# A change to a kernel

A Trainium2 kernel in raw Bass. Each change is traced through the code before it is run; then its result is given, and at the end why.

## The inputs

From the reference program:

~~~python
D_MODEL = 1024
BATCH = 1
SEQ = 256
DEPTH = 2
DEC_BATCH = 8
DEC_SEQ = 4
PAST_LEN = 2048
PAGE_SIZE = 128
N_A_LAYERS = DEPTH // 2
N_B_LAYERS = DEPTH - N_A_LAYERS
N_DENSE = (DEPTH + 1) // 2
N_MOE = DEPTH // 2
CONV_CH = D_MODEL
CONV_W = 31
HEAD_DIM = 64
N_HEADS = D_MODEL // HEAD_DIM
N_KV_HEADS = 4
GROUP = N_HEADS // N_KV_HEADS
WINDOW = 128
BLOCK = WINDOW
NUM_BUCKETS = 32
MAX_DISTANCE = 128
D_FF = 2816
N_EXPERTS = 8
TOP_K = 2
D_FF_EXPERT = 3584
EPS = 1e-6
kernel_name = 'yoco_conformer_swa_sink_moe_step'
_drawn_inputs = setup_inputs
def setup_inputs(seed: int = 0) -> dict:
    key = jax.random.key(seed)
    ks = iter(jax.random.split(key, 40))
    def nrm(shape, scale):
        return jax.random.normal(next(ks), shape, jnp.float32) * scale
    def gain(shape):
        return 1.0 + nrm(shape, 0.02)
    HD = N_HEADS * HEAD_DIM
    return {
        'x_prompt': nrm((BATCH, SEQ, D_MODEL), 1.0),
        'x_sample': nrm((DEC_BATCH, DEC_SEQ, D_MODEL), 1.0),
        'state_conv': nrm((N_A_LAYERS, DEC_BATCH, CONV_W - 1, CONV_CH), 0.5),
        'cache_k_win': nrm((DEC_BATCH, WINDOW, N_KV_HEADS, HEAD_DIM), 1.0),
        'cache_v_win': nrm((DEC_BATCH, WINDOW, N_KV_HEADS, HEAD_DIM), 1.0),
        'g_conv_norm': gain((N_A_LAYERS, D_MODEL)),
        'w_pw1': nrm((N_A_LAYERS, D_MODEL, 2 * CONV_CH), D_MODEL ** -0.5),
        'b_pw1': nrm((N_A_LAYERS, 2 * CONV_CH), 0.02),
        'w_dw': nrm((N_A_LAYERS, CONV_W, CONV_CH), CONV_W ** -0.5),
        'b_dw': nrm((N_A_LAYERS, CONV_CH), 0.02),
        'g_ln': gain((N_A_LAYERS, CONV_CH)),
        'b_ln': nrm((N_A_LAYERS, CONV_CH), 0.02),
        'w_pw2': nrm((N_A_LAYERS, CONV_CH, D_MODEL), CONV_CH ** -0.5),
        'b_pw2': nrm((N_A_LAYERS, D_MODEL), 0.02),
        'g_kv_norm': gain((D_MODEL,)),
        'w_kv': nrm((D_MODEL, 2 * N_KV_HEADS * HEAD_DIM), D_MODEL ** -0.5),
        'g_k_norm': gain((HEAD_DIM,)),
        'g_attn_norm': gain((N_B_LAYERS, D_MODEL)),
        'w_q': nrm((N_B_LAYERS, D_MODEL, HD), D_MODEL ** -0.5),
        'g_q_norm': gain((N_B_LAYERS, HEAD_DIM)),
        'sinks': nrm((N_B_LAYERS, N_HEADS), 1.0),
        'w_o': nrm((N_B_LAYERS, HD, D_MODEL), HD ** -0.5),
        'rel_bias': nrm((NUM_BUCKETS, N_HEADS), 0.5),
        'g_ffn_norm': gain((N_DENSE, D_MODEL)),
        'w_gate': nrm((N_DENSE, D_MODEL, D_FF), D_MODEL ** -0.5),
        'w_up': nrm((N_DENSE, D_MODEL, D_FF), D_MODEL ** -0.5),
        'w_down': nrm((N_DENSE, D_FF, D_MODEL), D_FF ** -0.5),
        'g_moe_norm': gain((N_MOE, D_MODEL)),
        'w_router': nrm((N_MOE, D_MODEL, N_EXPERTS), D_MODEL ** -0.5),
        'w_e_gate': nrm((N_MOE, N_EXPERTS, D_MODEL, D_FF_EXPERT), D_MODEL ** -0.5),
        'w_e_up': nrm((N_MOE, N_EXPERTS, D_MODEL, D_FF_EXPERT), D_MODEL ** -0.5),
        'w_e_down': nrm((N_MOE, N_EXPERTS, D_FF_EXPERT, D_MODEL), D_FF_EXPERT ** -0.5),
    }
def setup_inputs(seed=0):
    import zlib
    import numpy as np
    out = dict(_drawn_inputs(seed))
    spreads = {}
    factors = {'g_kv_norm': 8.09,
     'g_attn_norm': 27.073,
     'g_q_norm': 35.761,
     'sinks': 18.446,
     'g_ffn_norm': 3.633,
     'b_ln': 2.754,
     'g_moe_norm': 8.0}
    for name, (base, spread) in spreads.items():
        noise = np.random.default_rng([zlib.crc32(name.encode()), seed]).standard_normal(out[name].shape)
        drawn = base * np.exp(spread * noise) if base else spread * noise
        out[name] = __import__('jax').numpy.asarray(drawn.astype(out[name].dtype))
    for name, factor in factors.items():
        out[name] = (out[name] * factor).astype(out[name].dtype)
    return out
~~~

## The kernel

This version passes the check below. Parts that the changes do not touch are left out, as marked.

~~~python
from contextlib import ExitStack
import numpy as np
import concourse.bass as bass
from concourse import mybir
F32 = mybir.dt.float32
F32R = mybir.dt.float32r
I32 = mybir.dt.int32
ALU = mybir.AluOpType
ACT = mybir.ActivationFunctionType
AX = mybir.AxisListType
P = 128
D = 1024
KT_D = D // P
SEQ, NB, DS = 256, 8, 4
NS = NB * DS
T = SEQ + NS
TT = [(0, 128), (128, 128), (256, NS)]
CW = 31
HD, NH, NKV, GR = 64, 16, 4, 4
WIN = 128
FF, FE, NE, TOP_K = 2816, 3584, 8, 2
# ... lines 22 to 27 left out
CH = 256
NCH = FE // CH
UPE = 3 * NCH
LAND, RING = 6, 4
# ... lines 32 to 39 stand in the diff
CONV_BEHIND = {3: 0, 5: 1, 7: 2}
TAPS_BEHIND = [9, 3, 3, 33, 3, 33, 3]
TAPS = 8
FILL = 5
GROUPS = [range(a, min(a + TAPS, CW)) for a in range(0, CW, TAPS)]
# ... lines 45 to 73 left out
RLEN = 384
def build(nc, io):
    with ExitStack() as ctx:
        def sb(name, shape, dt=F32, stack=ctx):
            return stack.enter_context(nc.sbuf_tensor(name, shape, dt))
        def sem(name):
            return ctx.enter_context(nc.semaphore(name))
        bank = [ctx.enter_context(nc.psum_tensor(f"bank{i}", [P, 512], F32)) for i in range(8)]
# ... lines 82 to 85 left out
        X = sb("X", [P, KT_D, T])
# ... lines 87 to 94 left out
        def phase(*tensors):
            phases[0] += 1
            with ExitStack() as stack:
                return [sb(f"{n}_{phases[0]}", s, dt, stack) for n, s, dt in tensors]
# ... lines 99 to 114 left out
        bias, S, pT, SS, bias_o = phase(
            *attn, ("bias", [P, 2, GR, 2 * P], F32), ("S", [P, 2, GR * 2 * P], F32),
            ("pT", [P, 2, 512], F32), ("SS", [P, 4, WIN + NS], F32), ("bias_o", [P, 4, NB, DS], F32))[8:]
        P3 = phase(("H_hi", [P, KT_D, T], F32R), ("heads_done", [P, GR, T], F32), ("P3", [P, GR, T], F32))[2]
        raw_flat = raw[:].rearrange("p a t -> p (a t)")
        QZ = raw_flat[:, 0:16 * 64].rearrange("p (n b r) -> p n b r", n=2, b=NB)
        bias_c = raw_flat[:, 1024:1024 + WIN]
        bias_n = small[:, 0, 28:28 + DS]
        r_tok = small[:, 1, 28:31]
        pTc = sq[:].rearrange("p a t -> p (a t)")[:, 0:512]
# ... lines 125 to 141 stand in the diff
            return vec[:, a:a + n]
        def c(name):
            return con[:, CON[name][0]:CON[name][1]]
        ident = c("ident")
        router = vec[:, VEC["router"][0]:VEC["router"][1]].rearrange("p (k e) -> p k e", k=KT_D)
        landed = [sem(f"landed{i}") for i in range(LAND)]
        hi_done = sem("hi_done")
        split = sem("split")
        used = sem("used")
        d_hi_done = sem("d_hi_done")
        d_split = sem("d_split")
        d_used = sem("d_used")
        in_vec, in_con, in_rel, in_state = (sem(n) for n in ("in_vec", "in_con", "in_rel", "in_state"))
        in_x = [sem(f"in_x{i}") for i in range(4)]
        sq_ready, sq_summed, sd_ready, rr_ready = (sem(n) for n in
                                                   ("sq_ready", "sq_summed", "sd_ready", "rr_ready"))
        raw_ready, h_hi_ready = sem("raw_ready"), sem("h_hi_ready")
        h_ready = [sem("h_ready_even"), sem("h_ready_odd")]
        dve_seq = sem("dve_seq")
        rel_sum, rb_ready, rb_stored = sem("rel_sum"), sem("rb_ready"), sem("rb_stored")
        sig_ready, u_ready, up_zero = sem("sig_ready"), sem("u_ready"), sem("up_zero")
        diag_ready, diag_used, cv_done, cp_ready = (sem(n) for n in ("diag_ready", "diag_used", "cv_done", "cp_ready"))
        in_dw, cs_ready = (sem(n) for n in ("in_dw", "cs_ready"))
        c_ready, mean_ready, xc_ready, ln_ready = (
            sem(n) for n in ("c_ready", "mean_ready", "xc_ready", "ln_ready"))
        pw2_done, x_conv = sem("pw2_done"), sem("x_conv")
        g_scaled, silu_ready, a_raw, a_hi_ready, a_ready = (
            sem(n) for n in ("g_scaled", "silu_ready", "a_raw", "a_hi_ready", "a_ready"))
        down_done, x_ffn = sem("down_done"), sem("x_ffn")
        kq_done, kq_sq, kq_ms, kq_sd, kq_ready = (
            sem(n) for n in ("kq_done", "kq_sq", "kq_ms", "kq_sd", "kq_ready"))
        v_done, v_ready, in_kc, in_vc = sem("v_done"), sem("v_ready"), sem("in_kc"), sem("in_vc")
        in_bias = [sem("in_bias0"), sem("in_bias1")]
        sc_done, s_ready, nm_ready, es_arg, p_ready, pn_ready = (
            sem(n) for n in ("sc_done", "s_ready", "nm_ready", "es_arg", "p_ready", "pn_ready"))
        pT_done, pT_ready, pv_done, o_hi_ready, o_ready = (
            sem(n) for n in ("pT_done", "pT_ready", "pv_done", "o_hi_ready", "o_ready"))
        kq_copied = sem("kq_copied")
        qz_zero, kq_scaled, rt_done, rt_ready = (sem(n) for n in ("qz_zero", "kq_scaled", "rt_done", "rt_ready"))
        qz_ready, kc_ready, in_bias_s = sem("qz_ready"), sem("kc_ready"), sem("in_bias_s")
        wo_done, x_attn = sem("wo_done"), sem("x_attn")
# ... lines 183 to 198 stand in the diff
        for _step in STEPS:
            TURNS.append(TURNS[-1] + (2 if _step is None else _step[1] + 1))
        owner = [i for i in range(len(STEPS)) for _ in range(TURNS[i + 1] - TURNS[i])]
        OUT_STEPS = [i for i, _step in enumerate(STEPS) if _step is None or _step[0] % 2 == 1]
        FIRST_UNITS = [(0, 0), (0, 1), (1, 0), (1, 1)]
        def sample_out(rows, ng, i):
            return bank[6][rows, 256 * ng:256 * ng + 256].rearrange("p (b i g t) -> p i g b t", b=NB, i=2, g=GR)[:, i]
        def sample_rows(dst, rows, ng):
            return dst[rows, GR * ng:GR * ng + GR, SEQ:T].rearrange("p g (b t) -> p g b t", b=NB)
# ... lines 208 to 213 left out
                return P3[:, :, 0:w]
            return S[:, P_HOME[s], 0:GR * w].rearrange("p (g s) -> p g s", g=GR)
        def toeplitz(head, n_heads, rows, first, cols):
# ... lines 217 to 223 stand in the diff
            for i in range(4):
                sp.dma_start(X[:, 2 * i:2 * i + 2, :], io["x"][:, 2 * i:2 * i + 2, :]).then_inc(in_x[i], 16)
            for n in range(DENSE):
                if n >= LAND:
                    sp.wait_ge(split, n - LAND + 1)
# ... lines 229 to 231 left out
                sp.dma_start(land[n % LAND][:, 0:cols], io["w_dense"][n, :, 0:cols]).then_inc(landed[n % LAND], 16)
            def expert_pass(first_trip):
                with sp.Fori(0, NE) as e:
                    trip = sp.snap(first_trip + e)
                    for u in range(UPE):
                        ch, j = divmod(u, 3)
                        if u < LAND:
                            sp.wait_ge(split, DENSE - LAND + 1 + u)
                        if j < 2:
                            sp.wait_ge(split, trip * (2 * NCH) + (DENSE + 2 * (ch - 2) + j + 1))
                        else:
                            sp.wait_ge(d_split, trip * NCH + (ch + 1))
                        slot = (DENSE + u) % LAND
                        sp.dma_start(land[slot][:], io["w_expert"][bass.ds(e, 1), u, :, :].rearrange(
                            "a p n -> (a p) n")).then_inc(landed[slot], 16)
            expert_pass(0)
            sp.wait_ge(route_ready, 1)
            passes = sp.value_load(trips[0:1, 0:1], min_val=1, max_val=PASSES)
            with sp.If(passes > 1):
# ... lines 251 to 260 stand in the diff
        def _(pe):
            def mm3(out, w, x, start, stop):
                pe.matmul(out, w[0], x[0], start=start, stop=False)
# ... lines 264 to 290 left out
            def conv(m):
# ... lines 292 to 296 left out
                for g, taps in enumerate(GROUPS):
                    pe.wait_ge(diag_ready, CW * m + taps[-1] + 1)
# ... lines 299 to 303 left out
                pe.sem_inc(cv_done, 1)
# ... lines 305 to 333 left out
            for d in range(KT_D):
# ... lines 335 to 343 left out
                if d % 2:
                    pe.wait_ge(pw2_done, d + 1)
                    pe.sem_inc(used, 1)
# ... lines 347 to 435 left out
            def scores(s):
# ... lines 437 to 440 left out
                if STEPS[s] is None:
                    pe.wait_ge(qz_ready, 1)
                    for b in range(NB):
                        pair, half = divmod(b, 2)
# ... lines 445 to 466 left out
            def turn_probs(s):
# ... lines 468 to 472 left out
                for m in range(TURNS[s], TURNS[s + 1]):
# ... lines 474 to 476 left out
                    for g in range(GR):
                        out = bank[4 + m % 2][:, P * g:P * g + P]
                        if STEPS[s] is None:
                            src = SS[:, g, 0:WIN] if kb == 0 else SS[:, g, WIN:WIN + NS]
# ... lines 481 to 520 left out
            def route_sums(k):
                pe.wait_ge(sq_ready, KT_D * 4 + k + 1)
                pe.wait_ge(hm_ready, k + 1)
                if k == 0:
                    pe.wait_ge(pick_zero, 1)
# ... lines 526 to 533 left out
                if k == KT_D - 1:
                    pe.matmul(STAT[:, 0:32], ident, pick[:, 0, 0:32], start=False, stop=True).then_inc(lg_done, 1)
# ... lines 536 to 543 left out
            for d in range(KT_D):
# ... lines 545 to 551 left out
                if d % 2:
                    pe.wait_ge(wo_done, d + 1)
                    pe.sem_inc(used, 1)
                if d >= 2:
                    route_sums(d - 2)
                    to_tokens(d - 2)
            pe.wait_ge(kv_stored, 80)
            pe.sem_inc(d_used, 2)
            for k in (KT_D - 2, KT_D - 1):
# ... lines 561 to 566 stand in the diff
                for j in range(i + 1):
                    m = TT[j][1]
                    pe.matmul(STAT[0:nt, 32 + NE * i:32 + NE * i + NE], (c("before") if j == i else c("ones"))[0:m, 0:nt],
                              sel[0:m, j, :], start=(j == 0), stop=(j == i))
            for j in range(3):
                m = TT[j][1]
                last = pe.matmul(STAT[:, 64:64 + NE], c("ones")[0:m, :], sel[0:m, j, :], start=(j == 0), stop=(j == 2))
            last.then_inc(pos_done, 1)
            def gather(trip, h):
                pe.wait_ge(xt_ready, 16 * (trip + 1))
                for k in range(4):
                    last = pe.transpose(bank[4 + h][:, P * k:P * k + P], xt[:, (4 * h + k) * P:(4 * h + k + 1) * P], ident)
                last.then_inc(gathered, 1)
            def slot_rows(out):
                for j, (t0, nt) in enumerate(TT):
# ... lines 582 to 591 stand in the diff
            keep_busy(bank[1], 6)
            gather(0, 0)
# ... lines 594 to 608 stand in the diff
                for k in range(4):
                    kk = 4 * h + k
                    last = mm3(bank[ch % 2][:, :], (xe_hi[:, kk * P:kk * P + P], xe_lo[:, kk * P:kk * P + P]),
# ... lines 612 to 617 stand in the diff
            gate_up(0, 0, 1)
            with pe.Fori(0, n_trips) as trip:
                def turn(ch):
                    pe.wait_ge(he_ready, trip * NCH + ch + 1)
                    for k in range(2):
                        last = pe.transpose(bank[6][:, P * k:P * k + P], he[:, P * k:P * k + P], ident)
                    last.then_inc(heT_done, 1)
                def down(ch):
                    pe.wait_ge(heT_ready, trip * NCH + ch + 1)
                    if ch == 0:
                        pe.wait_ge(oe_ready, trip * 2 + 2)
# ... lines 629 to 635 left out
                    last.then_inc(d_used, 1)
                for ch in range(NCH):
# ... lines 638 to 641 left out
                    else:
                        with pe.If(trip < n_trips - 1):
                            pe.wait_ge(xe_ready, trip * 2 + 3)
                            gate_up(trip, NCH, 0)
                        turn(ch)
                        with pe.If(trip < n_trips - 1):
# ... lines 648 to 668 stand in the diff
            act.dma_start(vec[:], io["vec"]).then_inc(in_vec, 16)
            n_hi = 0
            def hi_to(m):
                nonlocal n_hi
                while n_hi < min(m, DENSE):
# ... lines 674 to 678 left out
                    act.copy(w_hi[n % RING][:, 0:cols], land[n % LAND][:, 0:cols]).then_inc(hi_done, 1)
                    n_hi += 1
            def square(q, src, k):
                if KT_D * q + k >= 2:
                    act.wait_ge(sq_summed, KT_D * q + k - 1)
                act.activation(sq[:, k % 2, :], src[:, k, :], ACT.Square).then_inc(sq_ready, 1)
# ... lines 685 to 687 left out
            def h_hi(a, k, dst):
                m = h_number(a, k)
                act.wait_ge(raw_ready, m + 1)
                act.copy(dst[:, k, :], raw[:, m % RAW, :]).then_inc(h_hi_ready, 1)
# ... lines 692 to 700 left out
            def diagonals(m, g):
                if m >= 1:
                    act.wait_ge(diag_used, len(GROUPS) * (m - 1) + g + 1)
                for w in GROUPS[g]:
                    act.activation(diag[:, g, w - GROUPS[g][0], :], ident, ACT.Identity,
                                   scale=w_dw[:, PE_CHANNELS[m], w:w + 1]).then_inc(diag_ready, 1)
# ... lines 707 to 777 left out
            def head_square(i):
                src = K[:, i, :] if i < 2 else Q[:, i - 2, :]
# ... lines 780 to 846 left out
            for s in range(len(STEPS)):
# ... lines 848 to 851 left out
                for m in range(TURNS[s], TURNS[s + 1]):
# ... lines 853 to 855 left out
                    if STEPS[s] is not None:
                        act.copy(pT[:, m % 2, :], bank[4 + m % 2][:, :]).then_inc(pT_ready, 1)
                    elif m == TURNS[s]:
                        act.copy(pTc, bank[4 + m % 2][:, :]).then_inc(pT_ready, 1)
                    else:
                        act.copy(pTn, bank[4 + m % 2][0:NS, :]).then_inc(pT_ready, 1)
                if s == 0:
                    act.wait_ge(kq_ready, 2 + KT_D)
                    per_head = P * RLEN
                    for two in range(2):
                        for dst, first, cols in ((bias_c, P - 1, WIN), (bias_n, 2 * P - 1, DS)):
                            act.dma_start(dst[64 * two:64 * two + 64, :],
                                          bass.AP(tensor=io["rel_rows"].tensor, offset=first,
                                                  ap=[[per_head, NH], [RLEN - 1, DS], [1, cols]])).then_inc(in_bias_s, 16)
            o_hi(len(STEPS) - 1)
            def expert_hi(trip, ch, j):
                u = 3 * ch + j
                act.wait_ge(landed[(DENSE + u) % LAND], trip * (16 * UPE // LAND) + 16 * ((DENSE + u) // LAND + 1))
                if j < 2:
                    n = DENSE + 2 * ch + j
                    act.wait_ge(used, trip * (2 * NCH) + n - RING + 1)
                    act.copy(w_hi[n % RING][:], land[(DENSE + u) % LAND][:]).then_inc(hi_done, 1)
                else:
                    act.wait_ge(d_used, trip * NCH + ch + 1)
                    act.copy(d_hi[ch % 2][:], land[(DENSE + u) % LAND][:]).then_inc(d_hi_done, 1)
            def h_tok(h):
# ... lines 882 to 884 left out
                if h == 1:
                    act.wait_ge(rt_inverse, 1)
                for i, (t0, nt) in enumerate(TT):
                    if h == 0:
                        act.copy(H_tok[0:nt, i, 0:512], bank[4 + i][0:nt, :]).then_inc(htok_ready, 1)
                    else:
                        act.activation(H_tok[0:nt, i, 512:1024], bank[4 + i][0:nt, :], ACT.Identity,
                                       scale=rt[0:nt, i:i + 1]).then_inc(htok_ready, 1)
# ... lines 893 to 900 left out
            act.activation(rt[:], STAT[:, 0:3], ACT.Sqrt, bias=c("eps")).then_inc(sd_ready, 1)
            act.wait_ge(lg_ready, 1)
            act.activation(lg[:, 2], lg[:, 3], ACT.Exp).then_inc(ex_ready, 1)
            h_tok(1)
            act.wait_ge(htok_scaled, 3)
# ... lines 906 to 913 stand in the diff
            def xe_split(first, h):
                act.wait_ge(gathered, first + h + 1)
                act.copy(xe_hi[:, 512 * h:512 * h + 512], bank[4 + h][:, :]).then_inc(xe_hi_ready, 1)
# ... lines 917 to 920 left out
            xe_split(0, 1)
            silu(0, 0)
            with act.Fori(0, n_trips) as trip:
# ... lines 924 to 933 stand in the diff
                        with act.If(trip < n_trips - 1):
                            xe_split((trip + 1) * 2, 0)
                            xe_split((trip + 1) * 2, 1)
                            expert_hi(trip, NCH, 1)
                            expert_hi(trip, NCH + 1, 0)
                    if ch + 2 == NCH:
                        with act.If(trip < n_trips - 1):
                            expert_hi(trip, NCH, 0)
                    act.wait_ge(heT_done, trip * NCH + ch + 1)
                    act.wait_ge(d_used, trip * NCH + ch + 2)
                    act.copy(heT_hi[:], bank[6][:, 0:CH]).then_inc(heT_hi_ready, 1)
# ... lines 945 to 947 left out
                    elif ch + 1 == NCH:
                        with act.If(trip < n_trips - 1):
                            expert_hi(trip, NCH + 1, 1)
                            silu(trip, NCH)
# ... lines 952 to 960 stand in the diff
        def _(dve):
            count = [0]
            def seq(ins):
                count[0] += 1
                ins.then_inc(dve_seq, 1)
                dve.wait_ge(dve_seq, count[0])
            n_lo = 0
            def lo_to(m):
                nonlocal n_lo
                while n_lo < min(m, DENSE):
# ... lines 971 to 973 left out
                    dve.tensor_tensor(w_lo[n % RING][:, 0:cols], land[n % LAND][:, 0:cols],
                                      w_hi[n % RING][:, 0:cols].bitcast(F32), ALU.subtract).then_inc(split, 1)
# ... lines 976 to 980 left out
            def h_lo_odd(a, k, hi, lo):
                m = h_number(a, k)
                dve.wait_ge(h_hi_ready, m + 1)
                dve.tensor_tensor(lo[:, k, :], raw[:, m % RAW, :], hi[:, k, :].bitcast(F32),
                                  ALU.subtract).then_inc(h_ready[1], 1)
            def gained(a, gain, k):
                m = h_number(a, k)
                dve.wait_ge(h_ready[m % 2], m // 2 - 1)
                dve.tensor_scalar(raw[:, m % RAW, :], X[:, k, :], v(gain, k), None, ALU.mult).then_inc(raw_ready, 1)
            dve.memset(Up[:, :, 0:CW - 1], 0.0).then_inc(up_zero, 1)
# ... lines 991 to 995 left out
            for k in range(KT_D):
# ... lines 997 to 999 left out
                dve.scalar_tensor_tensor(out=raw[:, m % RAW, :], in0=X[:, k, :], scalar=v("g_conv", k), in1=rr[:],
                                         op0=ALU.mult, op1=ALU.mult).then_inc(raw_ready, 1)
# ... lines 1002 to 1006 left out
            def tap(j, w):
# ... lines 1008 to 1016 left out
                else:
                    dve.wait_ge(dve_seq, tap_done[w % 2])
                    ins = dve.scalar_tensor_tensor(out=acc, in0=x, scalar=w_dw[:, j, w:w + 1], in1=acc,
# ... lines 1020 to 1023 left out
                if w == CW - 1:
                    dve.wait_ge(dve_seq, count[0])
                    dve.tensor_tensor(C[:, j, 0:SEQ], C[:, j, 0:SEQ], odd[:], ALU.add).then_inc(c_ready, 1)
            def sample_conv(j):
                out = C[:, j, SEQ:T]
                first = Us[:, j, :, 0:1]
# ... lines 1030 to 1035 left out
                dve.tensor_scalar(out, out, v("b_dw", j), None, ALU.add).then_inc(cs_ready, 1)
# ... lines 1037 to 1138 left out
            dve.tensor_copy(KC[:, :, :, WIN:WIN + DS],
                            K[:, :, SEQ:T].rearrange("p n (b t) -> p n b t", b=NB)).then_inc(kc_ready, 1)
# ... lines 1141 to 1144 left out
            def soft_args(s):
                sm = small[:, s % 2, :]
                dve.wait_ge(sc_done, s + 1)
                if STEPS[s] is None:
# ... lines 1149 to 1151 left out
                    for h in range(2):
                        src = bank[2 * (s % 2) + h][:, 0:2 * (WIN + NS)].rearrange("p (a s) -> p a s", a=2)
# ... lines 1154 to 1161 left out
                    dve.tensor_scalar(sm[:, 4:8], sm[:, 0:4], -1.0, None, ALU.mult).then_inc(nm_ready, 1)
                    dve.wait_ge(nm_ready, s + 1)
                    dve.tensor_scalar(sm[:, 12:16], sm[:, 4:8], v("sink_row"), None, ALU.add).then_inc(es_arg, 1)
# ... lines 1165 to 1180 left out
                dve.tensor_scalar(sm[:, 4:8], sm[:, 0:4], -1.0, None, ALU.mult).then_inc(nm_ready, 1)
                dve.tensor_tensor(sm[:, 12:16], v("sinks", GR * n, GR), sm[:, 0:4],
                                  ALU.subtract).then_inc(es_arg, 1)
# ... lines 1184 to 1222 left out
            def expert_lo(trip, ch, j):
                n, slot = DENSE + 2 * ch + j, (DENSE + 3 * ch + j) % LAND
                dve.wait_ge(hi_done, trip * (2 * NCH) + n + 1)
# ... lines 1226 to 1237 stand in the diff
                dve.wait_ge(wo_done, d + 1)
                dve.tensor_tensor(X[:, d, :], bank[d % 4][:, 0:T], X[:, d, :], ALU.add).then_inc(x_attn, 1)
                dve.wait_ge(x_attn, d + 1)
                dve.tensor_scalar(Hm[:, d, :], X[:, d, :], v("g_moe", d), None, ALU.mult).then_inc(hm_ready, 1)
                if d % 2 and d < KT_D - 1:
                    expert_lo(0, *FIRST_UNITS[d // 2])
            LG, SEL, EX, DIFF, TMP, COMB = (lg[:, i] for i in range(6))
            dve.wait_ge(sd_ready, 5)
            dve.reciprocal(rt[:], rt[:]).then_inc(rt_inverse, 1)
            dve.wait_ge(rt_inverse, 1)
            dve.wait_ge(lg_done, 1)
            seq(dve.tensor_tensor(LG, STAT[:, 8:8 + 3 * NE].rearrange("p (i e) -> p i e", i=3),
                                  rt[:].unsqueeze(2).to_broadcast([P, 3, NE]), ALU.mult))
            seq(dve.tensor_reduce(top[:, 0:3], LG, AX.X, ALU.max))
            dve.tensor_tensor(DIFF, LG, top[:, 0:3].unsqueeze(2).to_broadcast([P, 3, NE]),
                              ALU.subtract).then_inc(lg_ready, 1)
# ... lines 1254 to 1261 left out
            dve.tensor_scalar(SEL, TMP, TOP_K - 0.5, None, ALU.is_lt).then_inc(sel_ready, 1)
# ... lines 1263 to 1272 left out
            for p in range(PASSES):
                dve.tensor_copy(gate_of[:, :, NE * p:NE * p + NE], COMB)
                last = dve.tensor_scalar(slot_of[:, :, NE * p:NE * p + NE], TMP, -float(SLOTS * p), None, ALU.add)
            seq(last)
            def place(t):
                dve.tensor_copy(tok[:, :, 1:2], gate_of[:, :, bass.ds(t, 1)])
                for i, (t0, nt) in enumerate(TT):
                    last = dve.tensor_scalar(pick[0:nt, i, :], c("iota")[0:nt, :], slot_of[0:nt, i, bass.ds(t, 1)],
                                             None, ALU.is_equal)
                last.then_inc(P_ready, 1)
# ... lines 1283 to 1289 stand in the diff
            dve.tensor_copy(slot_gate[:], next_gate[:]).then_inc(gates_ready, 1)
            seq(dve.tensor_reduce(top[:, 8:9], STAT[:, 64:64 + NE], AX.X, ALU.max))
            seq(dve.tensor_scalar(top[:, 9:10], top[:, 8:9], SLOTS + 0.5, 1.0, ALU.is_gt, ALU.add))
            seq(dve.tensor_scalar(top[:, 10:11], top[:, 8:9], 2 * SLOTS + 0.5, None, ALU.is_gt))
            seq(dve.tensor_tensor(top[:, 11:12], top[:, 9:10], top[:, 10:11], ALU.add))
            seq(dve.tensor_scalar(top[:, 12:13], top[:, 11:12], float(NE), None, ALU.mult))
            dve.tensor_copy(trips[0:1, 0:2], top[0:1, 11:13]).then_inc(route_ready, 1)
            dve.wait_ge(route_ready, 1)
            n_trips = dve.value_load(trips[0:1, 1:2], min_val=NE, max_val=PASSES * NE)
            def xe_rest(first, h):
# ... lines 1300 to 1308 stand in the diff
                dve.tensor_tensor(d_lo[ch % 2][:], land[slot][:], d_hi[ch % 2][:].bitcast(F32),
                                  ALU.subtract).then_inc(d_split, 1)
            def gated(trip, ch):
                dve.wait_ge(esilu_ready, trip * NCH + ch + 1)
                dve.tensor_tensor(he[:], silu_g[:], bank[ch % 2][:, CH:2 * CH], ALU.mult).then_inc(he_ready, 1)
# ... lines 1314 to 1319 left out
            with dve.Fori(0, n_trips) as trip:
                for ch in range(NCH):
                    if ch > 0:
# ... lines 1323 to 1331 stand in the diff
                            xe_rest((trip + 1) * 2, 0)
                            xe_rest((trip + 1) * 2, 1)
                            expert_lo(trip, NCH, 1)
                            expert_lo(trip, NCH + 1, 0)
                    dve.wait_ge(heT_hi_ready, trip * NCH + ch + 1)
                    dve.tensor_tensor(heT_lo[:], bank[6][:, 0:CH], heT_hi[:].bitcast(F32),
                                      ALU.subtract).then_inc(heT_ready, 1)
# ... lines 1339 to 1341 left out
                    elif ch + 2 == NCH:
                        with dve.If(trip < n_trips - 1):
                            expert_lo(trip, NCH, 0)
                    else:
                        with dve.If(trip < n_trips - 1):
# ... lines 1347 to 1369 stand in the diff
                for k in tiles:
                    pool.wait_ge(h_hi_ready, h_number(a, k) + 1)
                    pool.tensor_tensor(lo[:, k, :], raw[:, h_number(a, k) % RAW, :], hi[:, k, :].bitcast(F32),
                                       ALU.subtract).then_inc(h_ready[0], 1)
            pool.dma_start(w_dw[:], io["w_dw"]).then_inc(in_dw, 16)
            pool.dma_start(relb[:], io["relb"]).then_inc(in_rel, 16)
            pool.dma_start(buckets[:], io["buckets"]).then_inc(in_rel, 16)
            pool.wait_ge(landed[0], 16)
            pool.dma_start(Us[:], io["state"]).then_inc(in_state, 16)
# ... lines 1379 to 1385 left out
            pool.dma_start(io["conv_p"], Up[:, :, SEQ:SEQ + CW - 1]).then_inc(conv_stored, 16)
            pool.dma_start(io["conv_s"], Us[:]).then_inc(conv_stored, 16)
            h_lo_even(1, range(0, KT_D, 2), H_hi, H_lo)
            h_lo_even(2, range(0, KT_D, 2), G_hi, G_lo)
            for f in range(FT):
                pool.wait_ge(a_hi_ready, f + 1)
                pool.tensor_tensor(A_lo[:, f % (FH + 1), :], raw[:, f % RAW, :],
                                   A_hi[:, f % (FH + 1), :].bitcast(F32), ALU.subtract).then_inc(a_ready, 1)
            h_lo_even(3, range(KT_D), H_hi, H_lo)
            pool.dma_start(io["v_s"][:, 0:WIN - DS, :].rearrange("b s n -> s b n"), io["vc"][DS:WIN, :, :]).then_inc(kv_stored, 16)
            pool.wait_ge(rr_ready, 4)
            for i in range(2 + KT_D):
                dst = K[:, i, :] if i < 2 else Q[:, i - 2, :]
                pool.wait_ge(kq_copied, i + 1)
                pool.tensor_tensor(dst, dst, rr[:], ALU.mult).then_inc(kq_scaled, 1)
# ... lines 1401 to 1412 left out
            pool.dma_start(io["k_p"], K[:, :, P:2 * P]).then_inc(kv_stored, 16)
            pool.dma_start(io["k_s"], KC[:]).then_inc(kv_stored, 16)
            pool.dma_start(io["v_p"], V[:, 1, :]).then_inc(kv_stored, 16)
            pool.dma_start(bass.AP(tensor=io["v_s"].tensor, offset=(WIN - DS) * 256,
                                   ap=[[WIN * 256, NB], [256, DS], [1, 256]]), V[0:NS, 2, :]).then_inc(kv_stored, 16)
            def gather_rows(trip):
                pool.wait_ge(rows_ready, trip + 1)
                pool.sem_inc(rows_seen, 1)
                pool.indirect_dma_start(xt[:], None, h_rows[:, :],
# ... lines 1422 to 1440 stand in the diff
    large = exact + (np.log(np.maximum(n, 1) / exact) / np.log(128 / exact) * (32 - exact)).astype(np.int32)
    return np.where(n < exact, n, np.minimum(large, 31)).astype(np.int32)
def _constants():
# ... lines 1444 to 1448 left out
    put("ident", np.eye(P))
# ... lines 1450 to 1468 left out
def _layout(i):
    f = {k: np.asarray(a) for k, a in i.items()}
    ch = lambda a: a.reshape(KT_D, P).T
# ... lines 1472 to 1496 left out
    for half in range(2):
# ... lines 1498 to 1509 left out
    dn = f["w_e_down"][0].reshape(NE, NCH, 2, P, D)
    w_expert[:, :, 2] = dn.transpose(0, 1, 3, 2, 4).reshape(NE, NCH, P, UNIT)
    state = np.zeros((P, KT_D, NB, DS + CW - 1), np.float32)
    state[..., :CW - 1] = f["state_conv"][0].reshape(NB, CW - 1, KT_D, P).transpose(3, 2, 0, 1)
    kc = np.zeros((P, 2, NB, WIN + DS), np.float32)
    kc[..., :WIN] = f["cache_k_win"].reshape(NB, WIN, 2, P).transpose(3, 2, 0, 1)
    vc = f["cache_v_win"].reshape(NB, WIN, 256).transpose(1, 0, 2)
    con, buckets = _constants()
    relb = np.concatenate([f["rel_bias"], np.ones((1, NH), np.float32)])
# ... lines 1519 to 1525 stand in the diff
    from concourse.bass_utils import run_bass_kernel_spmd
    nc = bacc.Bacc("TRN2", target_bir_lowering=False, num_devices=1)
    arrays = {f"in_{n}": np.ascontiguousarray(a) for n, a in _layout(inputs).items()}
    io = {n[3:]: nc.dram_tensor(n, list(a.shape), F32, kind="ExternalInput").ap() for n, a in arrays.items()}
    for n, shape in OUTS.items():
        io[n] = nc.dram_tensor(f"out_{n}", shape, F32, kind="ExternalOutput").ap()
    io["rel_rows"] = nc.dram_tensor("rel_rows", [NH * P * RLEN], F32, kind="Internal").ap()
# ... lines 1533 to 1539 stand in the diff
    return (y[:SEQ].reshape(1, SEQ, D), y[SEQ:].reshape(NB, DS, D),
            chan(o["conv_p"]).reshape(1, 1, CW - 1, D), chan(o["conv_s"])[:, DS:].reshape(1, NB, CW - 1, D),
            k_p, k_s, o["v_p"].reshape(1, WIN, NKV, HD), o["v_s"].reshape(NB, WIN, NKV, HD))
~~~

## The check

Each version is built for the chip and then run in the instruction-level simulator with its race detector on. The run must end, and the outputs must be finite and agree with the reference within bounds. A version can fail by a data race, a semaphore race, a deadlock, NaN or inf, wrong values, a read of memory that it has not written, or a refusal by the build. The simulator fills memory that was never written with NaN and refuses most reads of bytes that still belong to an earlier tile.

## Change 1, to the kernel above

~~~diff
--- before.py
+++ after.py
@@ -32,8 +32,8 @@
 RAW = 4
 SLOTS = 128
 PASSES = -(-T // SLOTS)
-TURN_AT = 3
-SCATTER_AT = KT_D + 2
+PLACE_AT = 4
+GATHER_AT = 11
 NOT_HERE = 4096.0
 DVE_CHANNELS = [0, 2, 4, 6]
 PE_CHANNELS = [1, 3, 5, 7]
@@ -125,17 +125,20 @@
         pTn = stats[:].rearrange("p a t -> p (a t)")[0:NS, 0:512]
         moe = [("d_hi0", [P, UNIT], F32R), ("d_hi1", [P, UNIT], F32R),
                ("d_lo0", [P, UNIT], F32R), ("d_lo1", [P, UNIT], F32R),
-               ("oe_hi", [SLOTS, D], F32R), ("oe_lo", [SLOTS, D], F32R), ("pick", [P, 3, SLOTS], F32),
-               ("PT", [SLOTS, T], F32R), ("tok", [P, 3, 2], F32), ("slot_row", [SLOTS, 1], I32),
+               ("oe", [SLOTS, D], F32), ("pick", [P, 3, SLOTS], F32),
+               ("tok", [P, 3, 2], F32), ("slot_row", [SLOTS, 1], I32), ("back_row", [SLOTS, 1], I32),
+               ("empty_row", [SLOTS, 1], F32), ("spare_row", [SLOTS, 1], F32),
                ("slot_gate", [SLOTS, 1], F32), ("next_gate", [SLOTS, 1], F32), ("slot_of", [P, 3, PASSES * NE + 1], F32),
                ("gate_of", [P, 3, PASSES * NE + 1], F32), ("lg", [P, 6, 3, NE], F32), ("rt", [P, 3], F32),
                ("cmp", [P, 2, 3, NE, NE], F32), ("top", [P, 16], F32), ("trips", [1, 2], I32)]
-        (d_hi0, d_hi1, d_lo0, d_lo1, oe_hi, oe_lo, pick, PT, tok, slot_row, slot_gate, next_gate, slot_of, gate_of, lg, rt,
+        (d_hi0, d_hi1, d_lo0, d_lo1, oe, pick, tok, slot_row, back_row, empty_row, spare_row, slot_gate, next_gate,
+         slot_of, gate_of, lg, rt,
          cmp_, top, trips, xe_hi, xe_lo, xt, silu_g, he, heT_hi, heT_lo) = phase(
             *moe, ("xe_hi", [P, D], F32R), ("xe_lo", [P, D], F32R), ("xt", [SLOTS, D], F32),
             ("silu_g", [P, CH], F32), ("he", [SLOTS, CH], F32), ("heT_hi", [P, CH], F32R), ("heT_lo", [P, CH], F32R))
-        Hm, H_tok, zero_row = phase(*moe, ("Hm", [P, KT_D, T], F32), ("H_tok", [P, 3, D], F32),
-                                    ("zero_row", [1, D], F32))[-3:]
+        Hm, H_tok, zero_rows, X_tok1 = phase(*moe, ("Hm", [P, KT_D, T], F32), ("H_tok", [P, 3, D], F32),
+                                             ("zero_rows", [SLOTS, D], F32), ("X_tok1", [P, D], F32))[-4:]
+        X_tok = [oe, X_tok1, raw_flat[:, 0:D]]
         d_hi, d_lo = [d_hi0, d_hi1], [d_lo0, d_lo1]
         def v(name, k=0, n=1):
             a = VEC[name][0] + k
@@ -183,16 +186,16 @@
         hm_ready, lg_done, lg_ready, htok_done, htok_ready, ex_ready, sel_ready, pos_done, route_ready = (
             sem(n) for n in ("hm_ready", "lg_done", "lg_ready", "htok_done", "htok_ready", "ex_ready",
                              "sel_ready", "pos_done", "route_ready"))
-        h_stored, rt_inverse, htok_scaled, rows_placed, rows_ready, gates_ready, xt_ready, oe_hi_ready, zero_made, pick_zero, zero_stored, rows_seen, gate_kept = (
+        h_stored, rt_inverse, htok_scaled, rows_placed, rows_ready, gates_ready, xt_ready, zero_made, pick_zero, zero_stored, rows_seen, gate_kept = (
             sem(n) for n in ("h_stored", "rt_inverse", "htok_scaled", "rows_placed", "rows_ready", "gates_ready",
-                             "xt_ready", "oe_hi_ready", "zero_made", "pick_zero",
+                             "xt_ready", "zero_made", "pick_zero",
                              "zero_stored", "rows_seen", "gate_kept"))
-        P_ready, gathered, xe_hi_ready, xe_ready, PT_done, PT_ready = (
-            sem(n) for n in ("P_ready", "gathered", "xe_hi_ready", "xe_ready", "PT_done", "PT_ready"))
+        P_ready, gathered, xe_hi_ready, xe_ready = (
+            sem(n) for n in ("P_ready", "gathered", "xe_hi_ready", "xe_ready"))
         esilu_ready, he_ready, heT_done, heT_hi_ready, heT_ready = (
             sem(n) for n in ("esilu_ready", "he_ready", "heT_done", "heT_hi_ready", "heT_ready"))
-        oe_ready, y_done, y_added = (
-            sem(n) for n in ("oe_ready", "y_done", "y_added"))
+        oe_ready, y_first, y_placed, y_free, xtok_done, xtok_ready, back_ready = (
+            sem(n) for n in ("oe_ready", "y_first", "y_placed", "y_free", "xtok_done", "xtok_ready", "back_ready"))
         stored, conv_stored, kv_stored = sem("stored"), sem("conv_stored"), sem("kv_stored")
         STEPS = [(0, 0), (0, 1), (1, 0), (1, 1), None, (2, 0), (2, 1), (3, 0), (3, 1)]
         TURNS = [0]
@@ -217,7 +220,7 @@
             per_head = P * RLEN
             return bass.AP(tensor=io["rel_rows"].tensor, offset=head * per_head + first,
                            ap=[[RLEN - 1, rows], [per_head, n_heads], [1, cols]])
-        h_rows = nc.dram_tensor("h_rows", [T + 1, D], F32, kind="Internal").ap()
+        h_rows = nc.dram_tensor("h_rows", [T + SLOTS, D], F32, kind="Internal").ap()
         block = ctx.enter_context(nc.Block())
         @block.sync
         def _(sp):
@@ -251,10 +254,8 @@
                 with sp.Fori(1, passes) as p:
                     expert_pass(p * NE)
             n_trips = sp.value_load(trips[0:1, 1:2], min_val=NE, max_val=PASSES * NE)
-            for half in range(2):
-                sp.wait_ge(y_added, n_trips * KT_D + 4 * (half + 1))
-                sp.dma_start(io["y"][:, 4 * half:4 * half + 4, :], X[:, 4 * half:4 * half + 4, :]).then_inc(stored, 16)
-            sp.wait_ge(stored, 32)
+            sp.wait_ge(y_free, n_trips + 1)
+            sp.sem_inc(stored, 1)
             sp.wait_ge(conv_stored, 32)
             sp.wait_ge(kv_stored, 80)
         @block.tensor
@@ -561,6 +562,14 @@
                 route_sums(k)
             for k in (KT_D - 2, KT_D - 1):
                 to_tokens(k)
+            def residual_to_tokens(i, first):
+                t0, nt = TT[i]
+                for h in range(2):
+                    for k in range(4):
+                        last = pe.transpose(bank[first + h][0:nt, P * k:P * k + P], X[:, 4 * h + k, t0:t0 + nt], ident)
+                    last.then_inc(xtok_done, 1)
+            residual_to_tokens(0, 0)
+            residual_to_tokens(2, 2)
             sel = lg[:, 1]
             pe.wait_ge(sel_ready, 1)
             for i, (t0, nt) in enumerate(TT):
@@ -582,10 +591,8 @@
                     last = pe.matmul(out[:, 0:2], pick[0:nt, j, :], tok[0:nt, j, :],
                                      start=(j == 0), stop=(j == 2))
                 last.then_inc(rows_placed, 1)
-            def turn_picks():
-                for j, (t0, nt) in enumerate(TT):
-                    last = pe.transpose(bank[4][:, t0:t0 + nt], pick[0:nt, j, :], ident[0:nt, 0:nt])
-                last.then_inc(PT_done, 1)
+            pe.wait_ge(xtok_ready, 4)
+            residual_to_tokens(1, 2)
             pe.wait_ge(P_ready, 1)
             slot_rows(bank[0])
             pe.wait_ge(htok_ready, 6)
@@ -594,15 +601,6 @@
             gather(0, 1)
             pe.wait_ge(route_ready, 1)
             n_trips = pe.value_load(trips[0:1, 1:2], min_val=NE, max_val=PASSES * NE)
-            def back(trip, k, out=bank[7], banks=1):
-                pe.wait_ge(oe_ready, trip * 2 + 2)
-                pe.wait_ge(PT_ready, trip + 1)
-                if k >= banks:
-                    pe.wait_ge(y_added, trip * KT_D + (k - banks + 1))
-                if banks == 1 and k == 0:
-                    pe.wait_ge(gates_ready, trip + 1)
-                pe.matmul(out[:, 0:T], oe_hi[:, P * k:P * k + P], PT[:, :], start=True, stop=False)
-                pe.matmul(out[:, 0:T], oe_lo[:, P * k:P * k + P], PT[:, :], start=False, stop=True).then_inc(y_done, 1)
             def gate_up(trip, ch, h):
                 n = DENSE + 2 * ch + h
                 pe.wait_ge(split, trip * (2 * NCH) + n + 1)
@@ -612,6 +610,8 @@
                                (w_hi[n % RING][:, 512 * k:512 * k + 512], w_lo[n % RING][:, 512 * k:512 * k + 512]),
                                kk == 0, kk == KT_D - 1)
                 last.then_inc(used, 1)
+            pe.sem_inc(oe_ready, 2)
+            pe.wait_ge(xtok_ready, 6)
             pe.wait_ge(xe_ready, 1)
             gate_up(0, 0, 0)
             pe.wait_ge(xe_ready, 2)
@@ -648,21 +648,14 @@
                             pe.wait_ge(xe_ready, trip * 2 + 4)
                             gate_up(trip, NCH, 1)
                     down(ch)
-                    if 1 <= ch <= KT_D:
-                        back(trip, ch - 1)
-                    if ch == SCATTER_AT + 1:
+                    if ch == GATHER_AT:
                         with pe.If(trip < n_trips - 1):
-                            pe.wait_ge(PT_ready, trip + 2)
                             gather(trip + 1, 0)
                             gather(trip + 1, 1)
-                    if ch == TURN_AT:
-                        turn_picks()
-                    if ch == TURN_AT + 3:
+                    if ch == PLACE_AT + 2:
                         with pe.If(trip < n_trips - 1):
                             pe.wait_ge(P_ready, trip + 2)
                             slot_rows(bank[5])
-            for k in range(KT_D):
-                back(n_trips, k, bank[4 + k % 4], 4)
         @block.scalar
         def _(act):
             act.dma_start(con[:], io["con"]).then_inc(in_con, 16)
@@ -906,8 +899,19 @@
             act.wait_ge(htok_ready, 6)
             for i, (t0, nt) in enumerate(TT):
                 act.dma_start(h_rows[t0:t0 + nt, :], H_tok[0:nt, i, :]).then_inc(h_stored, 16)
+            def residual_rows(i, first, n):
+                t0, nt = TT[i]
+                for h in range(2):
+                    act.wait_ge(xtok_done, n + h + 1)
+                    act.copy(X_tok[i][0:nt, 512 * h:512 * h + 512], bank[first + h][0:nt, :]).then_inc(xtok_ready, 1)
+                act.wait_ge(xtok_ready, n + 2)
+                act.dma_start(io["y"][t0:t0 + nt, :], X_tok[i][0:nt, :]).then_inc(y_first, 16)
+            act.wait_ge(pick_zero, 1)
+            residual_rows(0, 0, 0)
+            residual_rows(2, 2, 2)
             expert_hi(0, *FIRST_UNITS[3])
             expert_hi(0, 0, 2)
+            residual_rows(1, 2, 4)
             expert_hi(0, 1, 2)
             act.wait_ge(route_ready, 1)
             n_trips = act.value_load(trips[0:1, 1:2], min_val=NE, max_val=PASSES * NE)
@@ -924,10 +928,6 @@
                 for ch in range(NCH):
                     if ch > 0:
                         silu(trip, ch)
-                    if ch == SCATTER_AT:
-                        act.wait_ge(PT_done, trip + 1)
-                        act.wait_ge(y_done, trip * KT_D + KT_D)
-                        act.copy(PT[:, :], bank[4][:, 0:T]).then_inc(PT_ready, 1)
                     if 2 <= ch + 1 < NCH:
                         expert_hi(trip, ch + 1, 2)
                     elif ch + 1 == NCH:
@@ -952,9 +952,8 @@
                             expert_hi(trip, NCH, 2)
                 act.wait_ge(d_used, trip * NCH + NCH + 2)
                 act.wait_ge(gates_ready, trip + 1)
-                for h in range(2):
-                    act.activation(oe_hi[:, 512 * h:512 * h + 512], bank[2 + h][:, :], ACT.Identity,
-                                   scale=slot_gate[:, 0:1]).then_inc(oe_hi_ready, 1)
+                act.wait_ge(y_free, trip + 1)
+                act.activation(oe[:, 0:512], bank[2][:, :], ACT.Identity, scale=slot_gate[:, 0:1]).then_inc(oe_ready, 1)
                 with act.If(trip < n_trips - 1):
                     expert_hi(trip, NCH + 1, 2)
         @block.vector
@@ -1226,12 +1225,10 @@
                 dve.tensor_tensor(w_lo[n % RING][:], land[slot][:], w_hi[n % RING][:].bitcast(F32),
                                   ALU.subtract).then_inc(split, 1)
             dve.wait_ge(kv_stored, 80)
-            dve.memset(oe_hi[:].bitcast(F32), 0.0).then_inc(oe_ready, 1)
-            dve.memset(oe_lo[:].bitcast(F32), 0.0).then_inc(oe_ready, 1)
             dve.memset(pick[:], 0.0).then_inc(pick_zero, 1)
-            dve.memset(PT[:].bitcast(F32), 0.0).then_inc(PT_ready, 1)
-            dve.memset(zero_row[:], 0.0).then_inc(zero_made, 1)
+            dve.memset(zero_rows[:], 0.0).then_inc(zero_made, 1)
             seq(dve.tensor_reduce(top[:, 13:14], c("before"), AX.X, ALU.add))
+            seq(dve.tensor_scalar(empty_row[:], top[:, 13:14], -1.0, float(P - 1), ALU.mult, ALU.add))
             for i, (t0, nt) in enumerate(TT):
                 dve.tensor_scalar(tok[:, i, 0:1], top[:, 13:14], float(T - t0 - (P - 1)), None, ALU.add)
             for d in range(KT_D):
@@ -1283,7 +1280,9 @@
             def slot_row_of(n, src):
                 dve.wait_ge(rows_placed, n)
                 dve.tensor_copy(next_gate[:], src[:, 1:2]).then_inc(gate_kept, 1)
-                dve.tensor_scalar(slot_row[:], src[:, 0:1], -1.0, float(T), ALU.mult, ALU.add).then_inc(rows_ready, 1)
+                seq(dve.tensor_scalar(spare_row[:], src[:, 0:1], 0.5, empty_row[:, 0:1], ALU.is_lt, ALU.mult))
+                seq(dve.tensor_scalar(spare_row[:], spare_row[:], float(T), None, ALU.add))
+                dve.tensor_tensor(slot_row[:], spare_row[:], src[:, 0:1], ALU.subtract).then_inc(rows_ready, 1)
             place(0)
             slot_row_of(1, bank[0])
             dve.wait_ge(gate_kept, 1)
@@ -1300,9 +1299,6 @@
                 dve.wait_ge(xe_hi_ready, first + h + 1)
                 dve.tensor_tensor(xe_lo[:, 512 * h:512 * h + 512], bank[4 + h][:, :],
                                   xe_hi[:, 512 * h:512 * h + 512].bitcast(F32), ALU.subtract).then_inc(xe_ready, 1)
-            def add_back(trip, k, src=bank[7]):
-                dve.wait_ge(y_done, trip * KT_D + k + 1)
-                dve.tensor_tensor(X[:, k, :], src[:, 0:T], X[:, k, :], ALU.add).then_inc(y_added, 1)
             def expert_down_lo(trip, ch):
                 slot = (DENSE + 3 * ch + 2) % LAND
                 dve.wait_ge(d_hi_done, trip * NCH + ch + 1)
@@ -1323,9 +1319,10 @@
                         gated(trip, ch)
                     if 2 <= ch + 1 < NCH:
                         expert_down_lo(trip, ch + 1)
-                    if ch == TURN_AT + 1:
+                    if ch == PLACE_AT:
+                        dve.wait_ge(y_free, trip + 1)
+                        dve.tensor_copy(back_row[:], slot_row[:]).then_inc(back_ready, 1)
                         with dve.If(trip < n_trips - 1):
-                            dve.wait_ge(PT_done, trip + 1)
                             place(trip + 1)
                     if ch == NCH - 1:
                         with dve.If(trip < n_trips - 1):
@@ -1347,23 +1344,19 @@
                             expert_lo(trip, NCH + 1, 1)
                             gated(trip, NCH)
                             expert_down_lo(trip, NCH)
-                    if 1 <= ch <= KT_D:
-                        add_back(trip, ch - 1)
-                    if ch == TURN_AT + 4:
+                    if ch == PLACE_AT + 3:
                         with dve.If(trip < n_trips - 1):
+                            dve.wait_ge(back_ready, trip + 1)
                             slot_row_of(trip + 2, bank[5])
-                for h in range(2):
-                    dve.wait_ge(oe_hi_ready, trip * 2 + h + 1)
-                    dve.scalar_tensor_tensor(out=oe_lo[:, 512 * h:512 * h + 512], in0=bank[2 + h][:, :],
-                                             scalar=slot_gate[:, 0:1], in1=oe_hi[:, 512 * h:512 * h + 512].bitcast(F32),
-                                             op0=ALU.mult, op1=ALU.subtract).then_inc(oe_ready, 1)
+                dve.wait_ge(d_used, trip * NCH + NCH + 2)
+                dve.wait_ge(gates_ready, trip + 1)
+                dve.wait_ge(y_free, trip + 1)
+                dve.tensor_scalar(oe[:, 512:1024], bank[3][:, :], slot_gate[:, 0:1], None, ALU.mult).then_inc(oe_ready, 1)
                 with dve.If(trip < n_trips - 1):
                     dve.wait_ge(oe_ready, trip * 2 + 4)
                     dve.wait_ge(gate_kept, trip + 2)
                     dve.tensor_copy(slot_gate[:], next_gate[:]).then_inc(gates_ready, 1)
                     expert_down_lo(trip, NCH + 1)
-            for k in range(KT_D):
-                add_back(n_trips, k, bank[4 + k % 4])
         @block.gpsimd
         def _(pool):
             def h_lo_even(a, tiles, hi, lo):
@@ -1422,19 +1415,33 @@
                                         bass.IndirectOffsetOnAxis(ap=slot_row[:, 0:1], axis=0)).then_inc(xt_ready, 16)
             pool.sem_inc(d_split, 2)
             pool.wait_ge(zero_made, 1)
-            pool.dma_start(h_rows[T:T + 1, :], zero_row[:]).then_inc(zero_stored, 16)
+            pool.dma_start(h_rows[T:T + SLOTS, :], zero_rows[:]).then_inc(zero_stored, 16)
+            pool.dma_start(io["y"][T:T + SLOTS, :], zero_rows[:]).then_inc(zero_stored, 16)
             pool.wait_ge(rt_inverse, 1)
             for i, (t0, nt) in enumerate(TT):
                 pool.wait_ge(htok_ready, i + 1)
                 pool.tensor_scalar(H_tok[0:nt, i, 0:512], H_tok[0:nt, i, 0:512], rt[0:nt, i:i + 1], None,
                                    ALU.mult).then_inc(htok_scaled, 1)
             pool.wait_ge(h_stored, 48)
-            pool.wait_ge(zero_stored, 16)
+            pool.wait_ge(zero_stored, 32)
             gather_rows(0)
             pool.wait_ge(route_ready, 1)
             n_trips = pool.value_load(trips[0:1, 1:2], min_val=NE, max_val=PASSES * NE)
+            def add_rows(trip):
+                pool.wait_ge(oe_ready, trip * 2 + 4)
+                pool.wait_ge(back_ready, trip + 1)
+                pool.sem_inc(rows_seen, 1)
+                pool.indirect_dma_start(io["y"], bass.IndirectOffsetOnAxis(ap=back_row[:, 0:1], axis=0), oe[:], None,
+                                        compute_op=ALU.add).then_inc(y_placed, 16)
+                pool.wait_ge(y_placed, trip * 16 + 16)
+                pool.sem_inc(y_free, 1)
+            pool.wait_ge(y_first, 48)
+            pool.wait_ge(zero_stored, 32)
+            pool.sem_inc(y_free, 1)
             with pool.Fori(1, n_trips) as trip:
                 gather_rows(trip)
+                add_rows(trip - 1)
+            add_rows(n_trips - 1)
 def _t5_bucket(dist):
     n = np.maximum(dist, 0)
     exact = 16
@@ -1519,7 +1526,7 @@
     w_dw = f["w_dw"][0].reshape(CW, KT_D, P).transpose(2, 1, 0)
     return dict(x=x, vec=vec, w_dw=w_dw, con=con, relb=relb, buckets=buckets, state=state, kc=kc, vc=vc,
                 w_dense=np.stack(units), w_expert=w_expert.reshape(NE, UPE, P, UNIT))
-OUTS = {"y": [P, KT_D, T], "conv_p": [P, KT_D, CW - 1], "conv_s": [P, KT_D, NB, DS + CW - 1],
+OUTS = {"y": [T + SLOTS, D], "conv_p": [P, KT_D, CW - 1], "conv_s": [P, KT_D, NB, DS + CW - 1],
         "k_p": [P, 2, WIN], "k_s": [P, 2, NB, WIN + DS], "v_p": [WIN, 256], "v_s": [NB, WIN, 256]}
 def kernel(**inputs):
     import concourse.bacc as bacc
@@ -1533,7 +1540,7 @@
     build(nc, io)
     r = run_bass_kernel_spmd(nc, [arrays], core_ids=[0]).results[0]
     o = {n: np.asarray(r[f"out_{n}"]) for n in OUTS}
-    y = o["y"].transpose(2, 1, 0).reshape(T, D)
+    y = o["y"][0:T]
     chan = lambda a: np.moveaxis(a, (0, 1), (-1, -2)).reshape(*a.shape[2:], -1)
     k_p = chan(o["k_p"]).reshape(1, WIN, NKV, HD)
     k_s = chan(o["k_s"])[:, DS:].reshape(NB, WIN, NKV, HD)
~~~

### Trace

1. The hunks, in order.
 - Constants: `TURN_AT`/`SCATTER_AT` go; `PLACE_AT = 4`, `GATHER_AT = 11` come.
 - Tensors: `oe_hi`, `oe_lo`, `PT` go; `oe`, `back_row`, `empty_row`, `spare_row`, `zero_rows`, `X_tok1` come; `X_tok` aliases `oe` and `raw_flat`.
 - Semaphores: `y_done`, `y_added`, `PT_*`, `oe_hi_ready` go; `y_first`, `y_placed`, `y_free`, `xtok_*`, `back_ready` come.
 - `h_rows` and `y` become `[T + SLOTS, D]`; SP now waits for `y_free`.
 - PE: `residual_to_tokens` through banks 0-3; `back` and `turn_picks` go; `slot_rows(bank[5])` at ch 6, `gather` at ch 11.
 - ACT: `residual_rows`; it writes the first half of `oe`.
 - DVE: memsets change, `slot_row_of` gains two `seq` steps, `back_row` is copied at ch 4, `oe` second half is written.
 - Pool: two zero stores, `add_rows` as an accumulating scatter. Host: y is read as rows.

2. Layout. `UNIT` is taken as 2048 from `512 * k + 512` with k up to 3, so the four d tensors fill 32768 B. Then `oe` takes 4096 and the small tensors 4380 (pick 1536, tok 24, two index columns 8, two row columns 8, two gates 8, slot_of/gate_of 600, lg 576, rt 12, cmp 1536, top 64, trips 8). The next offset is about 41244. `Hm` ends at about 50460, `H_tok` at about 62748, `zero_rows` at about 66844, `X_tok1` at about 70940. The old list ended near 72080, so space is fine. `xe_hi`..`heT_lo` run about 41244-57628 and touch neither `zero_rows` nor `X_tok1`. `xt` (about 49436-53532) overlies `Hm` and `H_tok`; `pool.wait_ge(h_stored, 48)` comes before the first gather. The attention tensors underneath are left out, so whether a `wo` operand lies under about 62748-66844 cannot be settled from the printed lines.

3. Do the residual transposes read finished X and free banks? `route_sums(7)` waits for `hm_ready` 8, and each `hm_ready` follows `dve.wait_ge(x_attn, d + 1)`, so X is complete and banks 0-3 have been read. Tile 1 reuses banks 2 and 3 after `xtok_ready` 4, which also covers `slot_rows(bank[0])` and `keep_busy(bank[1], 6)`. The `gate_up` and `down` matmuls come after `xtok_ready` 6. Counts: tiles 0, 2, 1 give `xtok_done` 2, 4, 6, matching n = 0, 2, 4.

4. First write of `oe`: ACT waits for `pick_zero`, which DVE signals after `kv_stored` 80. `X_tok[2]` is raw columns 0-1023 of 1152, on 32 partitions; its QZ readers came earlier on PE, before the transposes that signal `xtok_done`. The three y stores sum to `y_first` 48, and the first `y_free` follows that, so the trip 0 write of `oe` cannot overtake them.

5. Startup deadlock? ACT waits for tiles 0 and 2 before `expert_hi`; PE issues those before `sel_ready`. Tile 1 needs PE past `sel_ready`, which ACT's earlier `sd_ready` feeds. Nothing that DVE needs before `SEL` is printed as coming from ACT after `residual_rows(1, 2, 4)`. The chain moves.

6. Indices. The row sum of `before` is 127-p, as the passing `tok` formula implies, so `empty_row` = p. An empty slot gives T+p, an occupied one T-(T-token) = token. The largest is 415, inside 416 rows, and the indices of one scatter are distinct, as the Trainium skill requires for accumulate-add. Spare rows of `h_rows` and y are zeroed, with `zero_stored` 32 awaited.

7. Loop counts. `oe_ready`: 2 from PE, then 2 a trip, so 2t+4 after trip t; `add_rows(0)` waits for 4, trip 3 for 10, the last for 2n+2. `y_free`: 1, then +1 for each add; trip t waits for t+1; SP waits for n+1. `back_ready` t+1 comes at ch 4, before `slot_row_of` at ch 7. Pool runs gather(1), add(0), gather(2); PE's `gather(t+1)` at ch 11 needs only add(t-1). No cycle shows. The accumulates are one at a time through `y_placed`, with the SWDGE queue the skill asks for.

8. Removed waits. `PT_ready` and `PT_done` went with bank 4 and `pick`. `pick` was last read by `slot_rows`, whose `rows_placed` DVE has awaited. Bank 4's last readers are ordered by `xe_ready`; bank 5's slot rows by `rows_ready`, then `xt_ready`. `back_row[:] = slot_row[:]` reads a value written a trip earlier; DVE awaited `xe_hi_ready` in `xe_rest` meanwhile, which lies downstream of `rows_ready`.

9. The new steps in `slot_row_of`: write `spare_row` under `seq`, update it under `seq`, then read it in `tensor_tensor`. Does `seq` work here? It reads `count[0] += 1 ... dve.wait_ge(dve_seq, count[0])`. `count` is a Python integer, fixed while the code is traced. Outside the loop, as in `slot_row_of(1, bank[0])`, it matches.
 Inside `with dve.Fori(0, n_trips) as trip:` the body is traced once. Let C be the count on entry, with no other `seq` in the printed body. The two waits are the constants C+1 and C+2.
 - Trip 0: `dve_seq` goes C to C+1, then C+2; both waits hold as meant.
 - Trip 1: `dve_seq` is already C+2. The first instruction will take it to C+3, but `wait_ge(dve_seq, C+1)` is true at once. The second `tensor_scalar` reads `spare_row` with no wait on its writer, and `tensor_tensor` likewise reads behind a stale C+2.
 - Trip 6: `dve_seq` starts at C+12; the same.
 `n_trips` is at least 8, so the guard `trip < n_trips - 1` admits trips 0 to 6. The fault is met six times or more.

10. Could something else order those three? Between them stand only the two `seq` waits; no other engine intervenes. The skill says that the VectorE DRAIN does not make a same-engine read-after-write safe without a semaphore. The surrounding code agrees, awaiting its own increments in `dve.wait_ge(x_attn, d + 1)`, and other loop waits carry `trip`.

11. Weighing. Every schedule reaches trip 1 with the stale waits, so write and read of `spare_row` are unordered there. The semaphore's increments all come from one engine in order; the trouble is the memory access that the early wait leaves bare. Values may even come out right, but the race detector should report a data race on `spare_row` in the second trip. The unprinted attention layout is a lesser doubt.

Verdict before the run: it fails with a data race (chance of passing: 6 in 100).

### Result

The version failed with a data race.

~~~text
RaceCondition: Single-core race (core 0)
READ(spare_row_6) without proper synchronization with prior op WRITE(spare_row_6) which is DVE instruction #717, but this READ is only synchronized with DVE instructions through #711.
Prior Instruction I-8246 : DVE TensorScalarPtr out=[dt.float32@spare_row_6_set:[[1, 128], [1, 1]]] in=[dt.float32@bank5_set:[[512, 128], [1, 1]], 0.5, dt.float32@empty_row_6_set:[[1, 128], [1, 1]]] op0=AluOpType.is_lt reverse0=False op1=AluOpType.mult reverse1=False apply_transpose=False is_tensor_scalar_addr=False is_scalar_tensor_tensor=False is_tensor_tensor_scan=False negate_second_output=False  update:S[dve_seq]++1
Current Instruction I-8248 : DVE TensorScalarPtr wait:S[dve_seq]>=227 out=[dt.float32@spare_row_6_set:[[1, 128], [1, 1]]] in=[dt.float32@spare_row_6_set:[[1, 128], [1, 1]], 288] op0=AluOpType.add reverse0=False op1=AluOpType.bypass reverse1=False apply_transpose=False is_tensor_scalar_addr=False is_scalar_tensor_tensor=False is_tensor_tensor_scan=False negate_second_output=False  update:S[dve_seq]++1
~~~

## Trying a fix

Step 9 found this fault. The message shows the second spare_row step (add 288) reading behind dve_seq>=227, synchronized only through #711, while the first step's write is #717. One repair is two counts per call that grow with the trip; no other printed loop body calls seq.

~~~diff
--- before.py
+++ after.py
@@ -198,4 +198,5 @@
             sem(n) for n in ("oe_ready", "y_first", "y_placed", "y_free", "xtok_done", "xtok_ready", "back_ready"))
         stored, conv_stored, kv_stored = sem("stored"), sem("conv_stored"), sem("kv_stored")
+        spare_made = sem("spare_made")
         STEPS = [(0, 0), (0, 1), (1, 0), (1, 1), None, (2, 0), (2, 1), (3, 0), (3, 1)]
         TURNS = [0]
@@ -1281,6 +1282,8 @@
                 dve.wait_ge(rows_placed, n)
                 dve.tensor_copy(next_gate[:], src[:, 1:2]).then_inc(gate_kept, 1)
-                seq(dve.tensor_scalar(spare_row[:], src[:, 0:1], 0.5, empty_row[:, 0:1], ALU.is_lt, ALU.mult))
-                seq(dve.tensor_scalar(spare_row[:], spare_row[:], float(T), None, ALU.add))
+                dve.tensor_scalar(spare_row[:], src[:, 0:1], 0.5, empty_row[:, 0:1], ALU.is_lt, ALU.mult).then_inc(spare_made, 1)
+                dve.wait_ge(spare_made, n * 2 - 1)
+                dve.tensor_scalar(spare_row[:], spare_row[:], float(T), None, ALU.add).then_inc(spare_made, 1)
+                dve.wait_ge(spare_made, n * 2)
                 dve.tensor_tensor(slot_row[:], spare_row[:], src[:, 0:1], ALU.subtract).then_inc(rows_ready, 1)
             place(0)
~~~

Calls run with n = 1 and then n = trip + 2, one after another, so spare_made stands at 2n - 2 on entry and the waits for 2n - 1 and 2n name exactly the two writes of that call. One semaphore is added and only DVE raises it. The remaining risk is a fault in the later trips or in the last scatter, which the early stop hid; the printed counts there agree. Chance of passing: 85 in 100.

The patched version passed the check.

The pass confirms the cause and that the later trips and the last scatter hold in the simulator; the patched version was not run on a chip. The patch cures the fault: both waits now grow with `n`, and each covers a write that the next step reads, so no needless order comes in. It costs one semaphore and gives up no part of the change. No printed line shows another place to mend.

## Why change 1 failed

The deciding rule is the Trainium skill's on VectorE: the DRAIN does not make a same-engine read-after-write safe without a semaphore, and a `[P,1]` result was measured stale as the next op's scalar. Before the change, one `tensor_scalar` made `slot_row` straight from `src`, behind `rows_placed`, whose count `n` grows with the trip, so no intermediate needed a wait. A chip could thus pick wrong rows; not run.

The trace in hindsight. The verdict before the run was right. Step 9 decided it, with C = 226 by the message, and step 10 gave the chip rule. The sums recount: 41244, 70940, 57628, with 415 as the largest index and six stale trips when `n_trips` is 8. Step 2's `UNIT` is inferred and its attention layout is left out; steps 4 and 5 lean on left-out lines for the QZ readers and DVE's inputs. The failing run stopped at the race, but the patched version keeps the buffers and the startup order and ran to the end, so the simulator accepts them; the left-out lines themselves stay unread.

To carry over. When a helper that waits on a Python-side count is called from code moved into or already inside a device loop, check whether its constant still means anything on the second trip; a same-engine write and read on VectorE needs a live wait or an explicit drain.
